# A change to a kernel

A Trainium2 kernel in raw Bass. Each change is traced through the code before it is run; then its result is given, and at the end why.

## The inputs

From the reference program:

~~~python
D_MODEL = 1024
BATCH = 1
SEQ = 1024
DEPTH = 1
CHUNK = 64
D_MIX = D_MODEL
D_A = D_MIX // 2
H_A = 4
C_A = D_A // H_A
MIX_BLOCK = 128
D_B = D_MIX - D_A
HEAD_DIM = 64
H_B = D_B // HEAD_DIM
KV_B = 2
GQA = H_B // KV_B
WINDOW = 128
WIN_CHUNKS = WINDOW // CHUNK
N_BUCKETS = 32
MAX_DISTANCE = 128
IN_WIDTH = 2 * D_A + D_B + 2 * KV_B * HEAD_DIM
D_FF = -(-8 * D_MODEL // (3 * 256)) * 256
EPS = 1e-6
NEG = -1e30
kernel_name = "hybrid_sgu_swa_sink_t5_trunk"
_drawn_inputs = setup_inputs
def setup_inputs(seed: int = 0) -> dict:
    key = jax.random.key(seed)
    ks = jax.random.split(key, 18)
    f32 = jnp.float32
    nrm = lambda k, shape, s: jax.random.normal(k, shape, f32) * s
    return {
        "x": nrm(ks[0], (BATCH, SEQ, D_MODEL), 1.0),
        "mix_norm_g": 1.0 + nrm(ks[1], (DEPTH, D_MODEL), 0.05),
        "w_in": nrm(ks[2], (DEPTH, D_MODEL, IN_WIDTH), D_MODEL ** -0.5),
        "sgu_ln_g": 1.0 + nrm(ks[3], (DEPTH, D_A), 0.05),
        "sgu_ln_b": nrm(ks[4], (DEPTH, D_A), 0.02),
        "sgu_w": nrm(ks[5], (DEPTH, H_A, MIX_BLOCK, MIX_BLOCK), MIX_BLOCK ** -0.5),
        "sgu_b": 1.0 + nrm(ks[6], (DEPTH, H_A, MIX_BLOCK), 0.1),
        "sinks": nrm(ks[7], (DEPTH, H_B), 0.5),
        "rel_bias": nrm(ks[8], (N_BUCKETS, H_B), 0.5),
        "group_norm_g": 1.0 + nrm(ks[9], (DEPTH, D_MIX), 0.05),
        "w_out": nrm(ks[10], (DEPTH, D_MIX, D_MODEL), D_MIX ** -0.5),
        "ffn_norm_g": 1.0 + nrm(ks[11], (DEPTH, D_MODEL), 0.05),
        "w_gate": nrm(ks[12], (DEPTH, D_MODEL, D_FF), D_MODEL ** -0.5),
        "w_up": nrm(ks[13], (DEPTH, D_MODEL, D_FF), D_MODEL ** -0.5),
        "w_down": nrm(ks[14], (DEPTH, D_FF, D_MODEL), D_FF ** -0.5),
        "final_norm_g": 1.0 + nrm(ks[15], (D_MODEL,), 0.05),
    }
def setup_inputs(seed=0):
    import zlib
    import numpy as np
    out = dict(_drawn_inputs(seed))
    spreads = {}
    factors = {'sgu_ln_g': 11.454, 'sgu_ln_b': 27.865, 'sinks': 46.696, 'sgu_b': 3.105}
    for name, (base, spread) in spreads.items():
        noise = np.random.default_rng([zlib.crc32(name.encode()), seed]).standard_normal(out[name].shape)
        drawn = base * np.exp(spread * noise) if base else spread * noise
        out[name] = __import__('jax').numpy.asarray(drawn.astype(out[name].dtype))
    for name, factor in factors.items():
        out[name] = (out[name] * factor).astype(out[name].dtype)
    return out
~~~

## The kernel

This version passes the check below. Parts that the changes do not touch are left out, as marked.

~~~python
import concourse.bass as bass
from concourse import mybir
from contextlib import ExitStack
def bucket_runs(chunk, window, n_buckets, max_distance):
    nb = n_buckets // 2
    exact = nb // 2
    assert max_distance == exact * 2 ** ((nb - exact) // 2)
    def bucket(rel):
        n = abs(rel)
        far = n if n < exact else min(exact + (n * n // (exact * exact)).bit_length() - 1, nb - 1)
        return (nb if rel > 0 else 0) + far
    runs = []
    for at, rel in enumerate(range(1 - window, chunk)):
# ... lines 14 to 18 left out
def hybrid_trunk_layer(nc, x, xT, mix_gT, w_in, sgu_ln_g, sgu_ln_b, sgu_w, sgu_b, sinks, rel_bias,
# ... lines 20 to 22 left out
    P = 128
    ROWS, D = x.shape
# ... lines 25 to 27 left out
    HA = sgu_w.shape[0]
# ... lines 29 to 41 left out
    C = 512
    HT = T // 2
    assert T == 8 and K == 8 and HA == 4 and G == 4 and D == 2 * C and DA == C
    BASE = -(-(nc.sbuf_usable_end - nc.sbuf_bytes_remaining) // 64) * 64
    def at(name, kb, shape, dtype=F32):
        n = 4
        for s in shape[1:]:
            n *= s
        offset = BASE + int(kb * 1024)
        assert offset + n <= nc.sbuf_usable_end, name
        return nc.alloc_sbuf_tensor_at(name, shape, dtype, offset=offset)
# ... lines 53 to 71 left out
    sgu_wT, Bc = at("sgu_wT", 202, [P, HA, P]), at("Bc", 204, [P, HA, P])
    NV = K + 2 * HA
    vecs, ones = at("vecs", 206, [NV, P]), at("ones", 206.5, [P, P])
    PR = ("P1", "P2", "P6", "P5", "P7", "P3", "P4")
    D_AT = {"D2": (64, 72, 176), "D1": (80, 88, 88), "D3": (0, 16, 16), "D4": (32, 48, 48)}
# ... lines 77 to 80 left out
    GP, U, V = at("GP", 168, [P, 4, C]), at("U", 40, [P, 4, C]), at("V", 56, [P, 4, C])
    W = [at("W0", 190, [P, C]), at("W1", 30, [P, C])]
    s1 = [at(f"s1_{i}", 112 + 2 * i, [P, 4, P]) for i in range(4)]
    s2 = [at(f"s2_{i}", 120 + 2 * i, [P, 4, P]) for i in range(4)]
    stg = [at(f"stg{i}", 160 + 2 * i, [P, 4, P]) for i in range(4)]
    stg_x = [at(f"stg_x{k}", 160 + 2 * k, [P, C]) for k in range(4)]
    wA_hi = [at(f"wA_hi{i}", 96 + 4 * i, [P, 4, P], F32R) for i in range(4)]
    wA_raw = [at(f"wA_raw{i}", 98 + 4 * i, [P, 4, P]) for i in range(4)]
    wA_lo = [at(f"wA_lo{i}", 98 + 4 * i, [P, 4, P], F32R) for i in range(4)]
# ... lines 90 to 97 stand in the diff
    S = at("S", 16, [P, KV, 2, 2, WIN])
    pT = at("pT", 8, [P, 2, C])
    yb = [at(f"yb{s}", a, [P, 2, G, P], F32R) for s, a in enumerate((12, 20))]
    yb_raw = at("yb_raw", 24, [P, G, P])
    yb_sq, yb_sum4 = at("yb_sq", 184, [P, G, P]), at("yb_sum4", 206, [P, P])
# ... lines 103 to 109 stand in the diff
    x2_sq_last = at("x2_sq_last", 16, [P, D])
    QT = HT
    B11 = at("B11", 128, [P, QT, 2, 4, P], F32R)
# ... lines 113 to 119 left out
    COMBO_HI.update(B11=B11[:, :, 0], B21=B21[:, :, 0])
    COMBO_LO.update(B11=B11[:, :, 1], B21=B21[:, :, 1])
# ... lines 122 to 133 left out
    WQ = C // 2
# ... lines 135 to 165 left out
    x2_dram = nc.dram_tensor("x2_rows", [T, P, D], F32, kind="Internal")
    a_dram = {n: nc.dram_tensor(f"act_{n}", [IT, P, C], F32, kind="Internal") for n in ("A11", "A12", "A22", "S1", "S2", "S3", "S4")}
    wT_dram = nc.dram_tensor("w_down_T", [IT, 4, P, C], F32, kind="Internal")
    xt = x.rearrange("(t p) d -> t p d", p=P)
    assert tuple(xT.shape) == (2, K, P, C) and tuple(mix_gT.shape) == (P, K)
# ... lines 171 to 177 left out
    ITEMS = ["k", "v"]
    UNITS = [(c, h) for c in ITEMS for h in range(2)]
    IN_A = {"P1": (0, 0), "P2": (0, 1), "P7": (1, 0), "P3": (0, 1), "P4": (1, 1)}
# ... lines 181 to 202 stand in the diff
        return 4 * ADDED.index(p) + i + 1
    def corner_at(p, i):
        return 4 + 4 * CORNERS.index(p) + CORNER_ORDER[p].index(i) + 1
# ... lines 206 to 209 left out
    IDX = {(p, m): 2 * n + m for n, p in enumerate(PR) for m in range(2)}
    NP = 2 * len(PR)
# ... lines 212 to 216 left out
    def out_at(r, n):
        return OUT.index((r, n)) + 1
    H2_BANK = {(r, kh): 7 for r in range(T) for kh in range(2)}
# ... lines 220 to 224 left out
    DOWN_BANK.update(P6=DOWN_BANK["P1"], P7=DOWN_BANK["P1"], P4=DOWN_BANK["P1"], P5=DOWN_BANK["P2"], P3=DOWN_BANK["P2"])
    DOWN_A = {"P1": "A11", "P2": "A12", "P3": "S4", "P4": "A22", "P5": "S1", "P6": "S2", "P7": "S3"}
    DOWN_T = {"P5": 1, "P6": 3, "P7": 0, "P4": 2}
# ... lines 228 to 238 left out
    def done_at(i, p, m):
        return IN_PRODUCTS + NP * i + IDX[p, m] + 1
    WARM = 15
    ROOT_BANK, MIX_BANK = (2, 7), (3, 4)
    STORES = [[slice(0, D)]] * (T - 1) + [[slice(0, C), slice(C, D)]]
    with ExitStack() as ctx:
        ps = ctx.enter_context(nc.psum_tensor("ps", [P, 8, C], F32))
        def sem(name):
            return ctx.enter_context(nc.semaphore(name))
        ident_set, ident_ready, consts_ready, zero_ready = (sem(n) for n in ("ident_set", "ident_ready", "consts_ready", "zero_ready"))
        wv0_in, rel_in, setup_in, ffng_in, fin_in = (
            sem(n) for n in ("wv0_in", "rel_in", "setup_in", "ffng_in", "fin_in"))
        bias_out, bias_in, rel_built = sem("bias_out"), sem("bias_in"), sem("rel_built")
        setup_T, gains_ready, wT_copied, wT_ready, rowsum_done, Bc_ready, sinks_ready = (
            sem(n) for n in ("setup_T", "gains_ready", "wT_copied", "wT_ready", "rowsum_done", "Bc_ready", "sinks_ready"))
        x_in = [sem(f"x_in{s}") for s in range(4)]
        x_sq, x_mse, x_rstd, rstd_T, roots_ready, hT_hi_ready, hT_ready = (
            sem(n) for n in ("x_sq", "x_mse", "x_rstd", "rstd_T", "roots_ready", "hT_hi_ready", "hT_ready"))
        block_in = [sem(f"block_in{k}") for k in range(K)]
        LOADED = [16 if k == 0 else 32 for k in range(K)]
        wv_hi_ready, wv_split = sem("wv_hi_ready"), sem("wv_split")
        va_done, v_ready, v_bn, v_stats, v_mse, v_rstd, vn_ready = (
            sem(n) for n in ("va_done", "v_ready", "v_bn", "v_stats", "v_mse", "v_rstd", "vn_ready"))
# ... lines 262 to 268 stand in the diff
        vwin_T, vwin_ready = sem("vwin_T"), sem("vwin_ready")
        logits_done, s_added, s_max, negm_ready, sinkd_ready, p_ready, sinke_ready, den_ready, rden_ready, pn_ready = (
            sem(n) for n in ("logits_done", "s_added", "s_max", "negm_ready", "sinkd_ready", "p_ready", "sinke_ready",
                             "den_ready", "rden_ready", "pn_ready"))
        p_T, pT_ready, pv_done, ybraw_ready, yb_hi_ready, yb_ready, yb_squared, yb_summed, yb_halved, yb_T, yb_totalled, msB_ready, rB_ready = (
            sem(n) for n in ("p_T", "pT_ready", "pv_done", "ybraw_ready", "yb_hi_ready", "yb_ready", "yb_squared", "yb_summed", "yb_halved", "yb_T", "yb_totalled",
                             "msB_ready", "rB_ready"))
        wo_hi_ready, wo_split = sem("wo_hi_ready"), sem("wo_split")
        x2_stored = [sem(f"x2_stored{s}") for s in range(3)]
        out_done, out_added, x2_sq, ms2_ready, rstd2_ready, x2n_ready, h2_T, h2_ready = (
            sem(n) for n in ("out_done", "out_added", "x2_sq", "ms2_ready", "rstd2_ready", "x2n_ready", "h2_T",
                             "h2_ready"))
        A11_in, A12_in, A2_in = ([sem(f"{n}_in{m}") for m in range(2)] for n in ("A11", "A12", "A2"))
        w_hi_ready, w_split, w_summed = sem("w_hi_ready"), sem("w_split"), sem("w_summed")
        T2_raw, T4_raw, combo_raw, combo_hi, combo_ready = (sem(n) for n in ("T2_raw", "T4_raw", "combo_raw", "combo_hi", "combo_ready"))
        prod_done, copied, c_summed, silu_done, a_ready, a_summed = (
            sem(n) for n in ("prod_done", "copied", "c_summed", "silu_done", "a_ready", "a_summed"))
        A11_out = [sem(f"A11_out{n}") for n in range(2)]
        A22_out, A12_S_out = sem("A22_out"), sem("A12_S_out")
        wd_in, wd_summed, wd_out = sem("wd_in"), sem("wd_summed"), sem("wd_out")
        y_in, step_hi, step_split, step_done, prod_out, y_added = (
            sem(n) for n in ("y_in", "step_hi", "step_split", "step_done", "prod_out", "y_added"))
        half_sq, half_mse = sem("half_sq"), sem("half_mse")
        x2n_half = sem("x2n_half")
# ... lines 293 to 295 left out
        def _(sp):
# ... lines 297 to 306 left out
            def in_block(dst, i, f, kh, done):
                c, ks = 2 * (i % 2) + f, slice(4 * kh, 4 * kh + 4)
                if i >= 2:
                    sp.dma_start(dst[:], w_in_k[:, ks, c * P:(c + 1) * P]).then_inc(done, 16)
                    return
                for g in range(KV):
                    col = 2 * DA + g * G * DH + c * DH
                    sp.dma_start(dst[:].rearrange("p k (g d) -> p k g d", g=KV)[:, :, g, :], w_in_k[:, ks, col:col + DH]).then_inc(done, 16)
            def woA_load(m):
                sp.dma_start(raw[m % 2][:], w_out[m * P:(m + 1) * P, :]).then_inc(raw_in[m % 2], 16)
# ... lines 317 to 356 left out
            sp.wait_ge(w_split, 2)
            for i in range(4):
                in_block(s1[i], i, 1, 0, slot_in[8 + i])
                in_block(stg[i], i, 1, 1, slot_in[8 + i])
            for i in range(4):
                sp.wait_ge(prod_done, 2 if i < 2 else 4)
                in_block(wB_raw[i], i, 0, 1, slot_in[4 + i])
            for k in range(4):
                sp.wait_ge(w_summed, k + 1)
                sp.dma_start(D_raw["D3"][:, k, :], xT[0, 4 + k]).then_inc(block_in[k], 16)
                sp.dma_start(stg_x[k][:], xT[0, k]).then_inc(block_in[k], 16)
# ... lines 368 to 405 stand in the diff
            def weights(i, block, m, extra=False):
                kh, f = {"A11": (0, 0), "A12": (1, 0), "A21": (0, 1), "A22": (1, 1)}[block]
                src = w_gu[m][:, 4 * kh:4 * kh + 4, (2 * i + f) * P:(2 * i + f + 1) * P]
                if extra:
                    sp.dma_start(A11x[m][:], src).then_inc(A12_in[m], 16)
                elif block == "A11":
                    if i:
                        sp.wait_ge(prod_done, done_at(i - 1, "P1", m))
                    sp.dma_start(w_r["P1", m][:], src).then_inc(A11_in[m], 16)
                elif block == "A12":
                    if i:
                        sp.wait_ge(prod_done, done_at(i - 1, "P2", m))
                    sp.dma_start(w_r["P2", m][:], src).then_inc(A12_in[m], 16)
                elif block == "A21":
                    if i:
                        sp.wait_ge(w_summed, summed_at(i - 1, "S3", m))
                    sp.dma_start(A21s[m][:], src).then_inc(A2_in[m], 16)
                else:
                    if i:
                        sp.wait_ge(w_split, split_at(i - 1, "P4", m))
                    sp.dma_start(A22s[m][:], src).then_inc(A2_in[m], 16)
# ... lines 427 to 471 left out
            def wd_load(n):
# ... lines 473 to 475 left out
                for f in range(2):
                    src = w_down_f[2 * i + f].rearrange("p (h n) -> p h n", h=2)[:, :, q * WQ:(q + 1) * WQ]
                    sp.dma_start(wd[:, 2 * f:2 * f + 2, :], src).then_inc(wd_in, 16)
            def wd_store(n):
                i, q = n // 2, n % 2
                sp.wait_ge(wd_summed, 4 * n + 4)
                dst = wT_dram.ap()[i].rearrange("t p n -> p t n")[:, :, q * WQ:(q + 1) * WQ]
                sp.dma_start(dst, wd[:]).then_inc(wd_out, 16)
            def step_load(s):
# ... lines 485 to 489 left out
                if p in DOWN_W:
                    f, h = DOWN_W[p]
                    src = w_down_f[2 * j + f][:, h * C:(h + 1) * C]
                else:
                    src = wT_dram.ap()[j, DOWN_T[p]]
# ... lines 495 to 564 left out
        def _(pool):
# ... lines 566 to 600 left out
            combine = nc.gpsimd.tensor_tensor
# ... lines 602 to 610 left out
            for i in range(4):
                pool.wait_ge(slot_in[i], 2 * BLOCK[i])
                pool.wait_ge(w_summed, i + 1)
                combine(s2[i][:], s1[i][:], s2[i][:], ALU.subtract).then_inc(w_summed, 1)
            for k in range(4):
                pool.wait_ge(d_scaled, D_SCALED["D3"] + 2 * k + 2)
                combine(D_raw["D3"][:, k], D_raw["D3"][:, k], stg_x[k][:], ALU.subtract).then_inc(d_summed, 1)
            for k in range(4):
                pool.wait_ge(d_scaled, D_SCALED["D4"] + k + 1)
                combine(D_raw["D4"][:, k], D_raw["D4"][:, k], D_raw["D2"][:, k], ALU.subtract).then_inc(d_summed, 1)
            def gate(g):
                h, half = GATES[g]
                if g == 0:
                    pool.wait_ge(ya_mixed, 2 * HA)
                pool.wait_ge(u_ready, g + 1)
                slot = vn[:, h, HT * half:HT * half + HT].rearrange("p t n -> p (t n)")
                combine(slot, slot, GATE_U[g], ALU.mult).then_inc(ya_gated, 1)
            def ya_sum(n):
                dst, src, squared = YA_SUMS[n]
                pool.wait_ge(ya_squared, squared)
                if n:
                    pool.wait_ge(ya_summed, n)
                combine(V[:, dst], V[:, dst], V[:, src], ALU.add).then_inc(ya_summed, 1)
            def rootA(half):
                cs = slice(HT * half, HT * half + HT)
                pool.wait_ge(ssqA_ready, half + 1)
                root(ssqA[:, cs], msA[:, cs], rA[:, cs], DA, msA_ready, rA_ready, half + 1)
# ... lines 638 to 650 stand in the diff
            ya_sum(1)
            gate(4)
            gate(5)
# ... lines 654 to 660 left out
            def w_sum(i, n, m):
                sub = nc.gpsimd.tensor_tensor
                if n == "S1":
# ... lines 664 to 666 left out
                    sub(w_r["P5", m][:], A21s[m][:], A22s[m][:], ALU.add).then_inc(w_summed, 1)
                elif n == "S2":
# ... lines 669 to 673 left out
                    pool.wait_ge(w_summed, summed_at(i, "S1", m))
# ... lines 675 to 760 left out
        def _(pe):
# ... lines 762 to 814 left out
            def unit(j):
                c, half = UNITS[j]
                pe.wait_ge(w_split, ITEMS.index(c) + 1)
                if j >= 2:
                    pe.wait_ge(c_out, j - 1)
# ... lines 820 to 824 left out
            IN_ROWS.update({p: (D_hi[n][:], D_lo[n][:]) for p, n in (("P6", "D2"), ("P5", "D1"), ("P7", "D3"), ("P4", "D4"))})
            def in_product(p, i):
                pe.wait_ge(w_split, in_split_at(p, i))
                if p == "P1":
                    if i < 2:
                        pe.wait_ge(c_out, 3 + i)
                    else:
                        pe.wait_ge(roots_ready, i - 1)
                elif p == "P2":
                    if i < 2:
                        pe.wait_ge(v_ready, T)
                    else:
                        pe.wait_ge(c_summed, added_at("P2", i - 2))
                elif p == "P6":
                    pe.wait_ge(combo_ready, 4)
                    pe.wait_ge(copied, copied_at("P1", i))
                elif p == "P5":
                    pe.wait_ge(combo_ready, 8)
# ... lines 843 to 861 stand in the diff
                    last = split_mm(ps[:, in_bank(p, i), :], (hi[:, k], lo[:, k]), (rows[0][:, k], rows[1][:, k]), k == 0 and not onto, k == 3, onto)
                last.then_inc(prod_done, 1)
            def spatial(m):
                h, half = m // 2, m % 2
                pe.wait_ge(vn_ready, T)
                if m >= 2:
                    pe.wait_ge(ya_mixed, m - 1)
# ... lines 869 to 873 left out
            def ya_totals(half):
                slot, summed = YA_TOTAL_AT[half]
                pe.wait_ge(ya_summed, summed)
                if half == 0:
                    pe.wait_ge(c_out, corner_at("P4", 3))
                else:
                    pe.wait_ge(ssqA_ready, 1)
                for t in range(HT):
                    last = nc.tensor.transpose(ps[:, 7, t * P:(t + 1) * P], V[:, slot, t * P:(t + 1) * P], ident[:])
# ... lines 883 to 961 left out
            for i in IN_ORDER["P4"][:3]:
                in_product("P4", i)
            probs_T(0, 0)
            in_product("P4", IN_ORDER["P4"][3])
# ... lines 966 to 969 left out
            def out_unit(r, n):
# ... lines 971 to 974 left out
                else:
                    pe.wait_ge(c_out, corner_at("P4", u))
                if n < 2:
# ... lines 978 to 984 stand in the diff
                    pe.wait_ge(yb_ready, r + 1)
                    lhs = [yb[r % 2][:, hl] for hl in range(2)]
                    rhs = (woB_hi, woB_lo)
                cs = slice(h * C, (h + 1) * C)
                for k in range(4):
                    if n == 2 and r == 0:
                        pe.wait_ge(wo_split, HA + k + 1)
                    last = split_mm(ps[:, u % 3, :], (lhs[0][:, k, :], lhs[1][:, k, :]), (rhs[0][:, k, cs], rhs[1][:, k, cs]), k == 0, k == 3)
                last.then_inc(out_done, 1)
            def h2_transposed(r, kh):
                if r == T - 1 and kh == 0:
# ... lines 996 to 998 left out
                if r == T - 2 and kh:
                    pe.wait_ge(out_added, out_at(T - 2, 3))
                elif r == T - 1:
                    pe.wait_ge(out_added, out_at(T - 1, 2 + kh))
                elif r or kh:
                    pe.wait_ge(h2_ready, 2 * r + kh)
# ... lines 1005 to 1041 left out
            def product(i, p, m):
# ... lines 1043 to 1077 left out
                dst = ps[:, bank(i, p, m), :].rearrange("p (t n) -> p t n", n=P)
# ... lines 1079 to 1119 left out
        def _(act_e):
# ... lines 1121 to 1172 left out
            def in_weight_hi(p, i):
                if p == "P1":
                    act_e.wait_ge(slot_in[i], 2 * BLOCK[i])
                elif p == "P2":
                    act_e.wait_ge(slot_in[4 + i], BLOCK[i])
                    act_e.wait_ge(prod_done, 2 if i < 2 else 4)
                elif p == "P6":
                    act_e.wait_ge(w_summed, 4 + i + 1)
                    act_e.wait_ge(prod_done, in_at("P1", i))
# ... lines 1182 to 1197 stand in the diff
                    act_e.wait_ge(d_summed, k + 1)
                else:
                    act_e.wait_ge(block_in[k if n == "D3" else 4 + k], LOADED[k if n == "D3" else 4 + k] + {"D2": 32, "D3": 80, "D4": 48}[n])
# ... lines 1201 to 1204 left out
            def d_to_hi(n, k):
                if n == "D1":
                    act_e.wait_ge(d_scaled, D_SCALED["D1"] + k + 1)
                else:
                    act_e.wait_ge(d_summed, 4 + k + 1 if n == "D2" else 8 + k + 1 if n == "D3" else 12 + k + 1)
                actv(D_hi[n][:, k], D_raw[n][:, k], ACT.Copy).then_inc(combo_hi, 1)
            def product_copy(p, i):
                act_e.wait_ge(prod_done, in_at(p, i))
                if p == "P1":
                    act_e.wait_ge(d_summed, i + 1)
                dst = {"P1": GP, "P6": U, "P5": V}[p]
                actv(dst[:, i], ps[:, in_bank(p, i), :], ACT.Copy).then_inc(copied, 1)
            def u_gelu(g):
                act_e.wait_ge(c_out, corner_at(CORNERS[g // 2], 2 + g % 2))
                actv(GATE_U[g], GATE_U[g], ACT.Gelu_apprx_tanh).then_inc(u_ready, 1)
            def ya_slot(g):
                h, half = GATES[g]
                return vn[:, h, HT * half:HT * half + HT]
# ... lines 1223 to 1233 stand in the diff
                if g == 0:
                    act_e.wait_ge(c_out, corner_at("P7", 1))
                elif g >= 4:
                    act_e.wait_ge(ya_summed, g - 3)
                actv(V[:, SQUARE_TO[g]], ya_slot(g).rearrange("p t n -> p (t n)"), ACT.Square).then_inc(ya_squared, 1)
# ... lines 1239 to 1241 left out
            def woA_piece(m):
                act_e.wait_ge(raw_in[m % 2], 32 + 16 * (m // 2))
                if m == 0:
                    act_e.wait_ge(gains_ready, 1)
                    act_e.wait_ge(prod_done, in_at("P6", 3))
                    act_e.wait_ge(d_summed, 16)
                actv(woA_hi[:, m, :], raw[m % 2][:], ACT.Copy, scale=grp_g[:, m:m + 1]).then_inc(wo_hi_ready, 1)
            for i in range(4):
                in_weight_hi("P1", i)
# ... lines 1251 to 1262 left out
            in_weight_hi("P6", 0)
            d_scale("D3", 0)
            product_copy("P1", 2)
            in_weight_hi("P6", 1)
            d_scale("D3", 1)
            d_scale("D3", 2)
            in_weight_hi("P6", 2)
            product_copy("P1", 3)
            d_scale("D3", 3)
            in_weight_hi("P6", 3)
            in_weight_hi("P5", 0)
            d_scale("D4", 0)
            d_scale("D4", 1)
            d_to_hi("D3", 0)
            in_weight_hi("P5", 1)
            d_scale("D4", 2)
            d_scale("D4", 3)
            d_to_hi("D3", 1)
            in_weight_hi("P5", 2)
            d_to_hi("D3", 2)
            d_to_hi("D3", 3)
# ... lines 1284 to 1330 stand in the diff
            def probabilities(r):
                act_e.wait_ge(negm_ready, r + 1)
                for g in range(KV):
# ... lines 1334 to 1358 left out
            def yb_square(r):
# ... lines 1360 to 1362 left out
                else:
                    act_e.wait_ge(c_out, corner_at("P3", 3))
# ... lines 1365 to 1369 left out
            def woB_piece(t):
                act_e.wait_ge(block_in[t], LOADED[t] + 80 + 32)
                if t == 0:
                    act_e.wait_ge(prod_done, in_at("P4", 1))
                elif t == 2:
                    act_e.wait_ge(ya_gated, 6)
                actv(woB_hi[:, t, :], woB_raw[t][:], ACT.Copy, scale=grp_g[:, HA + t:HA + t + 1]).then_inc(wo_hi_ready, 1)
# ... lines 1377 to 1379 left out
                    act_e.wait_ge(h2_T, 2 * r)
                actv((x2n if r < T - 1 else x2_sq_last)[:], xr[r % 3][:], ACT.Square, accum_out=ssq2[:, r:r + 1]).then_inc(x2_sq, 1)
            def h2_split(r, kh):
# ... lines 1383 to 1388 stand in the diff
                else:
                    dst = B22_raw[:, r - HT] if kh else T23_raw[:, r - HT, 1]
                    actv(dst.rearrange(flat), src, ACT.Copy).then_inc(combo_raw, 1)
# ... lines 1392 to 1401 left out
            def weight_hi(i, p, m):
# ... lines 1403 to 1412 left out
                else:
                    act_e.wait_ge(w_summed, summed_at(i, {"P5": "S1", "P6": "S2", "P7": "S3", "P3": "S4"}[p], m))
                    if i == 0 and p == "P3":
                        act_e.wait_ge(x2n_ready, T)
                src = A22s[m] if p == "P4" else w_r[p, m]
# ... lines 1418 to 1438 stand in the diff
            woB_piece(2)
            for r in range(T):
                if r + 1 < T:
# ... lines 1442 to 1447 stand in the diff
                    probs_to_sbuf(r + 1, 1)
                    if r:
                        h2_split(r - 1, 0)
# ... lines 1451 to 1474 left out
            def copy_product(i, n):
# ... lines 1476 to 1479 left out
                if n == 0:
                    dst = G1
                    if i:
                        act_e.wait_ge(a_ready, 4 * i - 3)
                elif n == 1:
                    dst = U1[i % 2]
# ... lines 1486 to 1491 left out
                elif n == 2:
                    dst = G2
                    if i:
                        act_e.wait_ge(a_ready, 4 * i - 1)
                elif n == 3:
                    dst = U2
                    if i:
                        act_e.wait_ge(A12_S_out, 80 * i)
                elif n == 4:
                    dst = G5
                    if i:
                        act_e.wait_ge(a_ready, 4 * i)
                else:
                    dst = U5
# ... lines 1506 to 1607 left out
        def _(dve):
# ... lines 1609 to 1630 left out
            def woA_piece(m):
                dve.wait_ge(wo_hi_ready, m + 1)
                if m == 0:
                    dve.wait_ge(prod_done, in_at("P5", 3))
                stt(woA_lo[:, m, :], raw[m % 2][:], grp_g[:, m:m + 1], woA_hi[:, m, :].bitcast(F32), ALU.mult, ALU.subtract).then_inc(wo_split, 1)
# ... lines 1636 to 1674 left out
            def evict(j):
# ... lines 1676 to 1678 left out
                rows = slice(CH + half * C, CH + (half + 1) * C)
                if j == 0:
                    dve.wait_ge(zero_ready, 3)
# ... lines 1682 to 1689 stand in the diff
                if n == "D1":
                    dve.wait_ge(d_summed, 4 + k + 1)
                tt(D_lo[n][:, k], D_raw[n][:, k], D_hi[n][:, k].bitcast(F32), ALU.subtract).then_inc(combo_ready, 1)
            def ya_mix(m):
                h, half = m // 2, m % 2
                dve.wait_ge(mix_done, m + 1)
                if m == 0:
                    dve.wait_ge(Bc_ready, 1)
                stt(vn[:, h, HT * half:HT * half + HT], ps[:, MIX_BANK[m % 2], :].rearrange("p (t n) -> p t n", n=P), ln_g[:, h:h + 1],
# ... lines 1699 to 1709 stand in the diff
                if p == "P4":
                    dve.wait_ge(prod_done, in_at(p, i))
                    src = ps[:, in_bank(p, i), :]
                else:
                    dve.wait_ge(c_summed, added_at(p, i))
                    src = {"P2": GP, "P7": V, "P3": U}[p][:, i]
                if i < 2:
                    if p == "P2" and i == 0:
                        dve.wait_ge(prod_done, in_at("P6", 3))
                    if p == "P7" and i == 0:
                        dve.wait_ge(ya_gated, 2)
                    chunks = "p (c q) -> p c q"
                    stt(qT[half][:, :, 2 * i + f, :], src.rearrange(chunks, q=CH), SCALE, roots[half][:].rearrange(chunks, q=CH), ALU.mult, ALU.mult).then_inc(c_out, 1)
                else:
                    tt(GATE_U[2 * CORNERS.index(p) + i - 2], src, roots[half][:], ALU.mult).then_inc(c_out, 1)
# ... lines 1725 to 1731 stand in the diff
                nc.vector.tensor_reduce(ssqA[:, HT * half:HT * half + HT], ps[:, 7, :].rearrange("p (t n) -> p t n", n=P), AX.X, ALU.add).then_inc(ssqA_ready, 1)
            evict(0)
            for i in range(4):
                in_weight_lo("P1", i)
# ... lines 1736 to 1740 left out
            in_weight_lo("P2", 0)
            in_weight_lo("P2", 1)
# ... lines 1743 to 1745 left out
            in_weight_lo("P2", 2)
            in_weight_lo("P2", 3)
# ... lines 1748 to 1750 left out
            in_weight_lo("P6", 0)
            in_weight_lo("P6", 1)
            product_add("P2", 0)
            d_to_lo("D1", 2)
            d_to_lo("D1", 3)
            product_add("P2", 1)
            ya_mix(4)
            ya_mix(5)
            in_weight_lo("P6", 2)
            product_add("P2", 2)
            corner("P2", 2)
            in_weight_lo("P6", 3)
            in_weight_lo("P5", 0)
            product_add("P2", 3)
            corner("P2", 3)
            ya_mix(6)
            ya_mix(7)
            for i in range(1, 4):
                in_weight_lo("P5", i)
            for k in range(4):
# ... lines 1771 to 1804 stand in the diff
            in_weight_lo("P4", 2)
            def add_bias(r):
                if r == 0:
# ... lines 1808 to 1812 left out
                for g in range(KV):
                    last = tt(S[:, g].rearrange("p c a j -> p c (a j)"), ps[:, 3 + g, :].rearrange("p (c n) -> p c n", c=2),
                              bias[:, g].rearrange("p a j -> p (a j)").unsqueeze(1).to_broadcast([P, 2, 2 * WIN]), ALU.add)
# ... lines 1816 to 1822 left out
            def maxima(r):
# ... lines 1824 to 1827 left out
                tt(sink_d, neg_m, neg_sink, ALU.subtract).then_inc(sinkd_ready, 1)
# ... lines 1829 to 1870 left out
            def h2_lo(r, kh):
                flat = "p k n -> p (k n)"
                if r < HT:
                    dve.wait_ge(combo_raw, 2 * r + kh + 1)
                    hi, lo = ((B11, B21)[kh][:, r, hl].rearrange(flat) for hl in range(2))
# ... lines 1876 to 1889 left out
            def h2_T3(r):
                T3 = T23_raw[:, r - HT, 1].rearrange("p k n -> p (k n)")
                dve.wait_ge(combo_raw, 2 * r + 2)
                tt(T3, ps[:, H2_BANK[r, 1], :], T3, ALU.subtract).then_inc(h2_ready, 1)
            def T2_to_lo(t):
                flat = "p k n -> p (k n)"
                dve.wait_ge(combo_hi, D_SPLIT + t + 1)
                dve.wait_ge(T4_raw, t + 1)
                tt(T23_lo[:, t, 0].rearrange(flat), T23_raw[:, t, 0].rearrange(flat), COMBO_HI["T2"][:, t].rearrange(flat).bitcast(F32),
                   ALU.subtract).then_inc(combo_ready, 1)
            def combo_to_lo(n):
                c = "p t k n -> p t (k n)"
                dve.wait_ge(combo_hi, D_SPLIT + HT + COMBOS.index(n) + 1)
                tt(COMBO_LO[n].rearrange(c), COMBO_RAW[n].rearrange(c), COMBO_HI[n].rearrange(c).bitcast(F32), ALU.subtract).then_inc(combo_ready, 1)
            def weight_lo(i, p, m):
                dve.wait_ge(w_hi_ready, split_at(i, p, m))
                if p == "P1" and i:
                    dve.wait_ge(w_summed, summed_at(i, "S3", m))
                elif p == "P2":
                    dve.wait_ge(w_summed, summed_at(i, "S4", m))
                elif p == "P5":
                    dve.wait_ge(w_summed, summed_at(i, "S2", m))
                elif p == "P6":
                    dve.wait_ge(w_summed, summed_at(i, "S4", m))
# ... lines 1914 to 1938 stand in the diff
            normal_probs(1)
            add_out(0, 1)
            add_out(1, 0)
            woB_piece(1)
            for r in range(T):
# ... lines 1944 to 1949 left out
                if r == 0:
                    ya_total_sums(1)
# ... lines 1952 to 1963 left out
                if r + 2 < T:
                    normal_probs(r + 2)
# ... lines 1966 to 1971 stand in the diff
                if r == T - 3:
                    weight_lo(0, "P1", 0)
# ... lines 1974 to 1980 left out
            def sum_product(i, n):
                g, m = n // 2, n % 2
                dst = ((G1, U1[i % 2]), (G5, U5), (G2, U2))[g][m]
                p = ("P2", "P7", "P3")[g]
                dve.wait_ge(prod_done, done_at(i, p, m))
                dve.wait_ge(copied, IN_COPIES + 6 * i + (1, 5, 3)[g] + m)
                tt(dst[:], ps[:, bank(i, p, m), :], dst[:], ALU.add).then_inc(c_summed, 1)
            def gate(i, n):
                dve.wait_ge(silu_done, 4 * i + n + 1)
                if n < 3:
                    u = (U1[i % 2], U5, U2)[n]
                    dve.wait_ge(c_summed, IN_ADDS + 6 * i + 2 * n + 2)
# ... lines 1993 to 2124 left out
~~~

## The check

Each version is built for the chip and then run in the instruction-level simulator with its race detector on. The run must end, and the outputs must be finite and agree with the reference within bounds. A version can fail by a data race, a semaphore race, a deadlock, NaN or inf, wrong values, a read of memory that it has not written, or a refusal by the build. The simulator fills memory that was never written with NaN and refuses most reads of bytes that still belong to an earlier tile.

## Change 1, to the kernel above

~~~diff
--- before.py
+++ after.py
@@ -90,8 +90,7 @@
     wB_hi = [at(f"wB_hi{i}", 128 + 4 * i, [P, 4, P], F32R) for i in range(4)]
     wB_raw = [at(f"wB_raw{i}", 130 + 4 * i, [P, 4, P]) for i in range(4)]
     wB_lo = [at(f"wB_lo{i}", 130 + 4 * i, [P, 4, P], F32R) for i in range(4)]
-    w4_raw = [at(f"w4_raw{i}", 20 + 2 * i, [P, 4, P]) for i in range(2)]
-    w4_lo = [at(f"w4_lo{i}", 20 + 2 * i, [P, 4, P], F32R) for i in range(2)]
+    s2_lo = [at(f"s2_lo{i}", 120 + 2 * i, [P, 4, P], F32R) for i in range(4)]
     qT = [at("qT0", 168, [P, NCH // 2, G, CH]), at("qT1", 176, [P, NCH // 2, G, CH])]
     V2 = at("V2", 0, [P, NCH, KV, DH])
     bias = at("bias", 188, [P, KV, 2, WIN])
@@ -103,7 +102,7 @@
     ya = at("ya", 96, [P, T, 2, HA, P], F32R)
     woA_hi, woA_lo = at("woA_hi", 64, [P, HA, D], F32R), at("woA_lo", 80, [P, HA, D], F32R)
     woB_hi, woB_lo = at("woB_hi", 32, [P, G, D], F32R), at("woB_lo", 48, [P, G, D], F32R)
-    woB_raw = [at(f"woB_raw{j}", 144 + 4 * j, [P, D]) for j in range(4)]
+    woB_raw = [at(f"woB_raw{j}", 128 + 4 * j, [P, D]) for j in range(4)]
     xr = [at(f"xr{s}", a, [P, D]) for s, a in enumerate((160, 164, 26))]
     x2n = at("x2n", 196.25, [P, D])
     ffn_gB = at("ffn_gB", 202, [P, D])
@@ -181,22 +180,22 @@
     IN_BANK_A, IN_BANK_B = (0, 1, 2, 7), (5, 6)
     IN_ORDER = {p: (2, 3, 0, 1) if p == "P4" else (0, 1, 2, 3) for p in PR}
     CORNER_ORDER = {p: (2, 3, 0, 1) if p in ("P2", "P4") else (0, 1, 2, 3) for p in PR}
-    IN_SPLITS = {p: (0, 2, 1, 3) if p == "P4" else (0, 1, 2, 3) for p in PR}
     BLOCK = (32, 32, 16, 16)
-    IN_SLOT = tuple(4 * b for b in BLOCK) + tuple((3 if i < 2 else 2) * b for i, b in enumerate(BLOCK)) + tuple((2 if i < 2 else 3) * b for i, b in enumerate(BLOCK))
+    IN_SLOT = tuple(n * b for n in (4, 2, 3) for b in BLOCK)
     D_SCALED, D_SPLITS = {"D2": 0, "D1": 4, "D3": 8, "D4": 16}, ("D2", "D1", "D3", "D4")
-    COPIED, ADDED, CORNERS = ("P1", "P6", "P5"), ("P2", "P7", "P3"), ("P2", "P7", "P3", "P4")
+    COPIED, ADDED, CORNERS = ("P1", "P6", "P5"), ("P2", "P5", "P7", "P3"), ("P2", "P7", "P3", "P4")
     CORNER = {"P2": (0, 1), "P7": (1, 0), "P3": (0, 0), "P4": (1, 1)}
     GATES = ((0, 1), (2, 1), (1, 0), (3, 0), (0, 0), (2, 0), (1, 1), (3, 1))
     GATE_U = (GP[:, 2], GP[:, 3], V[:, 2], V[:, 3], U[:, 2], U[:, 3], W[0][:], W[1][:])
     SQUARE_TO = (1, 0, 2, 3, 0, 3, 0, 3)
     YA_SUMS = ((1, 0, 2), (2, 3, 4), (2, 0, 5), (2, 3, 6), (1, 0, 7), (1, 3, 8))
+    YA_ROWS = (2, 3, 4, 5, 0, 1, 6, 7)
     YA_TOTAL_AT = ((2, 4), (1, 6))
-    IN_PRODUCTS, W_SPLITS, W_SUMS, D_SPLIT, IN_COPIES, IN_ADDS = 32, 30, 16, 16, 12, 12
+    IN_PRODUCTS, W_SPLITS, W_SUMS, D_SPLIT, IN_COPIES, IN_ADDS = 32, 30, 16, 16, 12, 16
     def in_at(p, i):
         return 4 + 4 * PR.index(p) + IN_ORDER[p].index(i) + 1
     def in_split_at(p, i):
-        return 2 + 4 * PR.index(p) + IN_SPLITS[p].index(i) + 1
+        return 2 + 4 * PR.index(p) + i + 1
     def copied_at(p, i):
         return 4 * COPIED.index(p) + i + 1
     def added_at(p, i):
@@ -262,7 +261,7 @@
         raw_in = [sem(f"raw_in{s}") for s in range(2)]
         slot_in = [sem(f"slot_in{n}") for n in range(NSLOT)]
         d_scaled, d_summed = sem("d_scaled"), sem("d_summed")
-        uv_added, c_out = sem("uv_added"), sem("c_out")
+        c_out = sem("c_out")
         mix_done, ya_mixed, u_ready, ya_gated, ya_hi_ready, ya_ready, ya_total, ya_squared, ya_summed, ssqA_ready, msA_ready, rA_ready = (
             sem(n) for n in ("mix_done", "ya_mixed", "u_ready", "ya_gated", "ya_hi_ready", "ya_ready", "ya_total", "ya_squared", "ya_summed",
                              "ssqA_ready", "msA_ready", "rA_ready"))
@@ -368,38 +367,31 @@
             sp.wait_ge(prod_done, in_at("P1", 3))
             for k in range(4):
                 sp.dma_start(D_raw["D4"][:, k, :], xT[1, 4 + k]).then_inc(block_in[4 + k], 16)
-            sp.wait_ge(ya_mixed, 2 * HA)
-            sp.dma_start(ffn_gB[:], ffn_norm_g.partition_broadcast(P)).then_inc(ffng_in, 16)
             for i in range(4):
+                sp.wait_ge(w_split, in_split_at("P5", i))
+                in_block(s1[i], i, 0, 1, slot_in[8 + i])
                 sp.wait_ge(prod_done, in_at("P6", i))
                 in_block(wA_raw[i], i, 1, 0, slot_in[i])
                 sp.wait_ge(d_summed, 8 + i + 1)
                 in_block(stg[i], i, 0, 0, slot_in[i])
             for i in range(4):
-                sp.wait_ge(prod_done, in_at("P5", i))
-                in_block(wB_raw[i], i, 0, 1, slot_in[4 + i])
-                if i == 1:
-                    sp.wait_ge(w_summed, 10)
-                    woA_load(0)
-            sp.wait_ge(w_summed, 12)
-            woA_load(1)
+                sp.wait_ge(w_summed, 8 + i + 1)
+                in_block(s2[i], i, 1, 1, slot_in[4 + i])
+            for m in range(2):
+                sp.wait_ge(w_summed, 12 + 2 * m + 2)
+                woA_load(m)
+            sp.wait_ge(ya_mixed, 2 * HA)
+            sp.dma_start(ffn_gB[:], ffn_norm_g.partition_broadcast(P)).then_inc(ffng_in, 16)
             for m in range(2, 4):
                 sp.wait_ge(wo_split, m - 1)
                 woA_load(m)
-            sp.wait_ge(prod_done, in_at("P7", 3))
-            for i in range(2, 4):
-                in_block(w4_raw[i - 2], i, 1, 1, slot_in[8 + i])
-            for i in range(2):
-                sp.wait_ge(prod_done, in_at("P3", i))
-                in_block(wB_raw[i], i, 1, 1, slot_in[4 + i])
             for i in range(2):
                 sp.wait_ge(wo_split, 3 + i)
                 sp.dma_start(xr[i][:], xt[i]).then_inc(x_in[i], 16)
             sp.wait_ge(prod_done, in_at("P3", 3))
             sp.dma_start(xr[2][:], xt[2]).then_inc(x_in[2], 16)
-            for n, t in enumerate((0, 2, 1, 3)):
-                sp.wait_ge(ya_ready, 5 + n)
-                sp.wait_ge(ya_squared, 5 + n)
+            for t in IN_ORDER["P4"]:
+                sp.wait_ge(prod_done, in_at("P4", t))
                 for g in range(KV):
                     row = DA + (g * G + t) * DH
                     sp.dma_start(woB_raw[t][g * DH:(g + 1) * DH, :], w_out[row:row + DH, :]).then_inc(block_in[t], 16)
@@ -638,13 +630,11 @@
             gate(0)
             gate(1)
             for i in range(4):
+                pool.wait_ge(slot_in[8 + i], 3 * BLOCK[i])
+                combine(s1[i][:], s1[i][:], s2[i][:], ALU.subtract).then_inc(w_summed, 1)
+            for i in range(4):
                 pool.wait_ge(slot_in[i], 4 * BLOCK[i])
                 combine(wA_raw[i][:], stg[i][:], wA_raw[i][:], ALU.subtract).then_inc(w_summed, 1)
-            for i in range(4):
-                pool.wait_ge(copied, copied_at("P5", i))
-                combine(U[:, i], U[:, i], V[:, i], ALU.add).then_inc(uv_added, 1)
-                pool.wait_ge(slot_in[4 + i], 2 * BLOCK[i])
-                combine(wB_raw[i][:], wB_raw[i][:], s2[i][:], ALU.subtract).then_inc(w_summed, 1)
             ya_sum(0)
             gate(2)
             gate(3)
@@ -843,19 +833,19 @@
                     if i < 2:
                         pe.wait_ge(c_summed, added_at("P2", i + 2))
                     else:
-                        pe.wait_ge(copied, copied_at("P5", i - 2))
+                        pe.wait_ge(c_summed, added_at("P5", i - 2))
                 elif p == "P7":
                     pe.wait_ge(combo_ready, 12)
                     pe.wait_ge(copied, copied_at("P6", i))
                 elif p == "P3":
                     if i < 2:
-                        pe.wait_ge(copied, copied_at("P5", i + 2))
+                        pe.wait_ge(c_summed, added_at("P5", i + 2))
                     else:
                         pe.wait_ge(c_summed, added_at("P3", i - 2))
                 else:
                     pe.wait_ge(combo_ready, 16)
                     pe.wait_ge(c_summed, added_at("P7", i))
-                hi, lo = (wA_hi[i], wA_lo[i]) if p in ("P1", "P6", "P7") else (wB_hi[i], w4_lo[i - 2] if p == "P4" and i >= 2 else wB_lo[i])
+                hi, lo = (wA_hi[i], wA_lo[i]) if p in ("P1", "P6", "P7") else (wB_hi[i], (s2_lo if p == "P4" else wB_lo)[i])
                 onto = p in ("P6", "P7", "P4")
                 rows = IN_ROWS[p]
                 for k in range(4):
@@ -978,7 +968,7 @@
                     if u == 0:
                         pe.wait_ge(wo_split, HA)
                     if r % HT == 0:
-                        pe.wait_ge(ya_ready, 8 if r else 6)
+                        pe.wait_ge(ya_ready, 8 if r else 4)
                     lhs = [ya[:, r, hl] for hl in range(2)]
                     rhs = (woA_hi, woA_lo)
                 else:
@@ -1182,16 +1172,15 @@
                 elif p == "P5":
                     act_e.wait_ge(prod_done, in_at("P2", i))
                 elif p == "P7":
+                    act_e.wait_ge(w_summed, 12 + i + 1)
+                elif p == "P3":
                     act_e.wait_ge(w_summed, 8 + i + 1)
-                elif p == "P3":
-                    act_e.wait_ge(w_summed, 12 + i + 1)
-                elif i < 2:
-                    act_e.wait_ge(slot_in[4 + i], 3 * BLOCK[i])
-                else:
-                    act_e.wait_ge(slot_in[8 + i], 3 * BLOCK[i])
+                    act_e.wait_ge(prod_done, in_at("P5", i))
+                else:
+                    act_e.wait_ge(slot_in[4 + i], 2 * BLOCK[i])
                     act_e.wait_ge(prod_done, in_at("P3", i))
                 hi = (wA_hi if p in ("P1", "P6", "P7") else wB_hi)[i]
-                src = s2[i] if p == "P6" else s1[i] if p == "P5" else w4_raw[i - 2] if p == "P4" and i >= 2 else (wA_raw if p in ("P1", "P7") else wB_raw)[i]
+                src = {"P1": wA_raw, "P2": wB_raw, "P6": s2, "P5": s1, "P7": wA_raw, "P3": s1, "P4": s2}[p][i]
                 actv(hi[:], src[:], ACT.Copy).then_inc(w_hi_ready, 1)
             def d_scale(n, k):
                 if n == "D1":
@@ -1223,11 +1212,10 @@
             def ya_hi_rows(g):
                 h, half = GATES[g]
                 act_e.wait_ge(ya_gated, g + 1)
-                if g == 0:
-                    act_e.wait_ge(w_summed, 16)
-                    act_e.wait_ge(w_split, in_split_at("P5", 3))
                 if g == 2:
                     act_e.wait_ge(prod_done, in_at("P7", 3))
+                if g == 0:
+                    act_e.wait_ge(prod_done, in_at("P4", 1))
                 actv(ya[:, HT * half:HT * half + HT, 0, h, :], ya_slot(g), ACT.Copy).then_inc(ya_hi_ready, 1)
             def ya_square(g):
                 act_e.wait_ge(ya_gated, g + 1)
@@ -1284,47 +1272,33 @@
             u_gelu(0)
             in_weight_hi("P5", 3)
             u_gelu(1)
-            product_copy("P6", 0)
-            d_to_hi("D4", 0)
-            product_copy("P6", 1)
-            d_to_hi("D4", 1)
-            product_copy("P6", 2)
-            d_to_hi("D4", 2)
-            in_weight_hi("P7", 0)
-            product_copy("P6", 3)
-            d_to_hi("D4", 3)
-            in_weight_hi("P7", 1)
-            product_copy("P5", 0)
-            in_weight_hi("P7", 2)
-            product_copy("P5", 1)
-            in_weight_hi("P7", 3)
-            product_copy("P5", 2)
-            in_weight_hi("P3", 0)
-            product_copy("P5", 3)
-            in_weight_hi("P3", 1)
+            for i in range(4):
+                product_copy("P6", i)
+                d_to_hi("D4", i)
+            for i in range(4):
+                product_copy("P5", i)
+                in_weight_hi("P7", i)
+            for i in range(4):
+                in_weight_hi("P3", i)
             woA_piece(0)
-            in_weight_hi("P3", 2)
             woA_piece(1)
-            in_weight_hi("P3", 3)
-            ya_hi_rows(0)
-            ya_hi_rows(1)
             ya_square(0)
             ya_square(1)
             u_gelu(2)
             u_gelu(3)
+            woA_piece(2)
             value_copy(0)
             value_copy(1)
-            woA_piece(2)
             in_weight_hi("P4", 0)
-            woA_piece(3)
             value_copy(2)
             value_copy(3)
+            in_weight_hi("P4", 1)
+            woA_piece(3)
+            ya_square(2)
             ya_hi_rows(2)
-            ya_square(2)
+            ya_square(3)
+            ya_hi_rows(3)
             in_weight_hi("P4", 2)
-            ya_hi_rows(3)
-            ya_square(3)
-            in_weight_hi("P4", 1)
             u_gelu(4)
             in_weight_hi("P4", 3)
             u_gelu(5)
@@ -1383,6 +1357,8 @@
                 flat = "p k n -> p (k n)"
                 act_e.wait_ge(h2_T, 2 * r + kh + 1)
                 src = ps[:, H2_BANK[r, kh], :]
+                if r == 0:
+                    act_e.wait_ge(*((ya_ready, 2 * HA) if kh else (wo_split, 2 * HA)))
                 if r < HT:
                     actv((B11, B21)[kh][:, r, 0].rearrange(flat), src, ACT.Copy)
                     actv(T14_raw[:, r, kh].rearrange(flat), src, ACT.Copy).then_inc(combo_raw, 1)
@@ -1418,21 +1394,19 @@
                 actv(w_h[p, m][:], src[:], ACT.Copy).then_inc(w_hi_ready, 1)
             for _half in probabilities(0):
                 pass
+            ya_square(4)
             ya_hi_rows(4)
-            ya_square(4)
+            ya_square(5)
             ya_hi_rows(5)
-            ya_square(5)
             u_gelu(6)
             u_gelu(7)
             probs_to_sbuf(0, 0)
-            ya_hi_rows(6)
-            ya_square(6)
             probs_to_sbuf(0, 1)
-            ya_hi_rows(7)
-            ya_square(7)
             woB_piece(0)
             yb_to_sbuf(0)
             yb_square(0)
+            ya_square(6)
+            ya_square(7)
             for _half in probabilities(1):
                 pass
             woB_piece(1)
@@ -1442,6 +1416,8 @@
                     probs_to_sbuf(r + 1, 0)
                 if r == 0:
                     woB_piece(3)
+                    for g in YA_ROWS[HT:]:
+                        ya_hi_rows(g)
                 if r:
                     x2_square(r - 1)
                 if r + 1 < T:
@@ -1682,8 +1658,8 @@
                 tt((kT if c == "k" else vT)[:, rows], ps[:, j % 2, :], roots[half][:], ALU.mult).then_inc(c_out, 1)
             def in_weight_lo(p, i):
                 dve.wait_ge(w_hi_ready, in_split_at(p, i))
-                hi, lo = (wA_hi[i], wA_lo[i]) if p in ("P1", "P6", "P7") else (wB_hi[i], w4_lo[i - 2] if p == "P4" and i >= 2 else wB_lo[i])
-                src = s2[i] if p == "P6" else s1[i] if p == "P5" else w4_raw[i - 2] if p == "P4" and i >= 2 else (wA_raw if p in ("P1", "P7") else wB_raw)[i]
+                hi, lo = (wA_hi[i], wA_lo[i]) if p in ("P1", "P6", "P7") else (wB_hi[i], (s2_lo if p == "P4" else wB_lo)[i])
+                src = {"P1": wA_raw, "P2": wB_raw, "P6": s2, "P5": s1, "P7": wA_raw, "P3": s1, "P4": s2}[p][i]
                 tt(lo[:], src[:], hi[:].bitcast(F32), ALU.subtract).then_inc(w_split, 1)
             def d_to_lo(n, k):
                 dve.wait_ge(combo_hi, 4 * D_SPLITS.index(n) + k + 1)
@@ -1699,11 +1675,10 @@
                     Bc[:, h, :].unsqueeze(1).to_broadcast([P, HT, P]), ALU.mult, ALU.add).then_inc(ya_mixed, 1)
             def product_add(p, i):
                 dve.wait_ge(prod_done, in_at(p, i))
-                if p == "P2":
-                    dve.wait_ge(copied, copied_at("P1", i))
-                else:
-                    dve.wait_ge(uv_added, i + 1)
-                dst = {"P2": GP, "P7": V, "P3": U}[p]
+                dve.wait_ge(copied, copied_at({"P2": "P1", "P5": "P5", "P7": "P5", "P3": "P5"}[p], i))
+                if p == "P3":
+                    dve.wait_ge(c_summed, added_at("P5", i))
+                dst = {"P2": GP, "P5": U, "P7": V, "P3": U}[p]
                 tt(dst[:, i], ps[:, in_bank(p, i), :], dst[:, i], ALU.add).then_inc(c_summed, 1)
             def corner(p, i):
                 f, half = CORNER[p]
@@ -1725,7 +1700,7 @@
             def ya_lo_rows(g):
                 h, half = GATES[g]
                 rows = slice(HT * half, HT * half + HT)
-                dve.wait_ge(ya_hi_ready, g + 1)
+                dve.wait_ge(ya_hi_ready, YA_ROWS.index(g) + 1)
                 tt(ya[:, rows, 1, h, :], vn[:, h, rows], ya[:, rows, 0, h, :].bitcast(F32), ALU.subtract).then_inc(ya_ready, 1)
             def ya_total_sums(half):
                 dve.wait_ge(ya_total, half + 1)
@@ -1771,34 +1746,38 @@
                 d_to_lo("D3", k)
             for k in range(3):
                 d_to_lo("D4", k)
-            in_weight_lo("P7", 0)
             corner("P2", 0)
             corner("P2", 1)
+            product_add("P5", 0)
             d_to_lo("D4", 3)
-            for i in range(1, 4):
-                in_weight_lo("P7", i)
+            in_weight_lo("P7", 0)
+            product_add("P5", 1)
+            in_weight_lo("P7", 1)
+            product_add("P5", 2)
+            in_weight_lo("P7", 2)
+            product_add("P5", 3)
+            in_weight_lo("P7", 3)
             in_weight_lo("P3", 0)
             in_weight_lo("P3", 1)
             product_add("P7", 0)
             corner("P7", 0)
             in_weight_lo("P3", 2)
-            woA_piece(0)
+            in_weight_lo("P3", 3)
             product_add("P7", 1)
             corner("P7", 1)
-            in_weight_lo("P3", 3)
+            woA_piece(0)
             product_add("P7", 2)
             corner("P7", 2)
-            ya_lo_rows(0)
             woA_piece(1)
             product_add("P7", 3)
             corner("P7", 3)
-            ya_lo_rows(1)
+            woA_piece(2)
             product_add("P3", 0)
             corner("P3", 0)
-            woA_piece(2)
+            in_weight_lo("P4", 0)
             product_add("P3", 1)
             corner("P3", 1)
-            in_weight_lo("P4", 0)
+            in_weight_lo("P4", 1)
             woA_piece(3)
             product_add("P3", 2)
             corner("P3", 2)
@@ -1914,25 +1893,22 @@
                 src = A22s[m] if p == "P4" else w_r[p, m]
                 tt(w_l[p, m][:], src[:], w_h[p, m][:].bitcast(F32), ALU.subtract).then_inc(w_split, 1)
             add_bias(0)
-            in_weight_lo("P4", 1)
             product_add("P3", 3)
+            corner("P3", 3)
             in_weight_lo("P4", 3)
-            corner("P3", 3)
             maxima(0)
             ya_lo_rows(2)
             corner("P4", 2)
-            ya_lo_rows(3)
             corner("P4", 3)
             normal_probs(0)
+            ya_lo_rows(3)
+            corner("P4", 0)
             ya_lo_rows(4)
-            corner("P4", 0)
             ya_lo_rows(5)
             corner("P4", 1)
-            ya_lo_rows(6)
-            ya_total_sums(0)
             add_bias(1)
             maxima(1)
-            ya_lo_rows(7)
+            ya_total_sums(0)
             yb_lo(0)
             add_out(0, 0)
             woB_piece(0)
@@ -1966,6 +1942,9 @@
                 if r and r + 1 < T:
                     h2_lo(r - 1, 1)
                 add_out(r, 3)
+                if r == 0:
+                    for g in YA_ROWS[HT:]:
+                        ya_lo_rows(g)
                 if r == T - 2:
                     T2_to_lo(0)
                     T2_to_lo(1)
~~~

### Trace

1. The hunks in order.
   - Layout: `w4_raw`/`w4_lo` (20 KB) go, `s2_lo` (120 KB, over `s2`) arrives, and `woB_raw` moves from 144 to 128 KB.
   - Tables: `IN_SPLITS` goes, `IN_SLOT` changes, "P5" joins `ADDED`, `YA_ROWS` is new, `IN_ADDS` is 16. `uv_added` is dropped.
   - SP: P3 weights load into `s1`, P4 weights into `s2`; the `woA` and `woB` loads get new waits, and the `ffn_gB` load moves, with its wait, behind `woA_load(0)` and `woA_load(1)`.
   - Pool: `s1 - s2` comes before the `wA_raw` sums, and the U add is gone.
   - PE: P5/P3 bank waits, P4 operands, `ya_ready` 4.
   - ACT: weight sources and waits, `ya_hi_rows` order, new waits in `h2_split`.
   - DVE: P5 adds, sources, reordering, and the last four `ya_lo_rows` inside r == 0.

2. Slot counts. One block adds 32 for i<2, else 16. `slot_in[8+i]` has the old s1 and stg blocks, then the new s1 block, so 3*BLOCK matches Pool. `slot_in[4+i]` has P2's `wB_raw`, then s2, so 2*BLOCK matches ACT. `slot_in[i]` reaches 4. `IN_SLOT` gives 4,2,3 in that order. The new s1 block is issued after `w_split` P5, downstream of Pool's earlier 2*BLOCK wait, so the increments of different generations do not mix.

3. Does reloading `s1[i]` overwrite P5's source? SP waits `w_split >= in_split_at("P5", i)`, for i=0 2+12+1=15. That increment is on DVE's subtraction reading s1, which itself waited for ACT's hi copy. Both reads are over. Pool's older read of s1 made P6's weights, split earlier. Closed.

4. `s2[i]` reload waits `w_summed` 9+i, which is now exactly `combine(s1, s1, s2)`. The P6 hi and lo reads precede P5's split, upstream of that combine. P4 hi waits 2*BLOCK and `prod_done` P3 i, freeing `wB_hi[i]`. `s2_lo[i]` is written in place after the hi copy and read by PE after `w_split`. These are SBUF F32R outputs of DVE, as the earlier lo tiles are.

5. `w_summed` renumbering: 9..12 is P3, 13..16 is P7. ACT P7 waits 12+i+1 and P3 waits 8+i+1 plus `prod_done` P5 i. `woA_load(0)` waits 14 and `woA_load(1)` 16, which cover the stg pairs 0/1 and 2/3. The address of `raw` is left out; the old thresholds 10 and 12 were the same P7 sums 2 and 4, so the condition is preserved.

6. Can DVE's P5 add collide with ACT in the bank? `product_copy("P5", i)` reads the bank and increments `copied`; `product_add("P5", i)` waits `copied` 8+i+1, above all four P6 copies, so U[i] exists as well. PE's next user waits on `c_summed` of P5, whose count follows both reads. The Trainium skill on PSUM says two engines on one bank and quadrant collide even for reads; this chain keeps them apart. P7 adds read V after `copied`; P3 adds also wait for `c_summed` of P5 on the same U[i]. The counts on DVE run P2 1..4, P5 5..8, P7 9..12, P3 13..16, equal to `added_at` and `IN_ADDS`.

7. Is there a cycle around P5? PE P5 2 needs DVE add P5 0, which needs ACT copy P5 0 and `corner("P2", 0/1)`, needing P6 3. ACT then does P7 hi 0, needing Pool sum 13. Pool needs SP loads gated by P5 splits, P6 products and D3 sums, all earlier. DVE's P7 lo 0 then follows, and add P5 1 needs copy P5 1, available without P5 2. P5 3 proceeds. No cycle.

8. Middle of the sequence. ACT issues P4 hi 0,1,2,3 and DVE lo 0,1,2,3, equal to the new `in_split_at`. Add P3 1 now sits behind lo P4 0, thus behind `value_copy(1)`; before the change it sat behind ACT `woA_piece(2)`, also after `value_copy(1)`. Add P3 2 now depends on `value_copy(3)`. PE's P3 products need only adds 0 and 1, so they do not close a loop. The value transposes' waits are left out.

9. Corners: the DVE order remains P2 2,3,0,1; P7 and P3 0..3; P4 2,3,0,1, matching `corner_at`. `probs_T(0,0)` precedes P4 1 on PE; DVE runs `normal_probs(0)` before `corner("P4", 1)`. No wait on the later product stands in front.

10. `ya` takes 4 KB per row, 96..128. Half 0 is g = 2,3,4,5 in rows 0..3 (96..112), overwriting wA after `prod_done` P7 3. Half 1 lies over s1/s2 at 112..128; g=0 waits `prod_done` P4 1, the last input product. ACT order 2,3,4,5,0,1,6,7 equals `YA_ROWS` and DVE uses the same. `ya_ready` 4 covers r=0..3, and 8 guards r=4.

11. Are totals stranded? ACT does squares 0..7 in order, with 6 and 7 before the loop. Pool sums 2 and 3 need 5 and 6. `ya_total_sums(0)` now follows `maxima(1)`; the bodies of maxima and the Pool tail are left out, but the printed `rootA` makes Pool wait on that total (`ssqA_ready`), and the total itself needs only Pool sums 0 to 3. `ya_total_sums(1)` is at r=0 after all squares.

12. `woB_raw[t]`, 128+4t, 4 KB, covers `wB_hi[t]` and `wB_lo[t]`. SP waits `prod_done` of P4 t in product order 2,3,0,1, after which both are dead. B11 is also 128..144: would it overwrite `woB_raw`? `h2_split(0,0)` now waits `wo_split` 8, after DVE's last raw read. The kh=1 branch waits `ya_ready` 8, matching vn still being read late. Addresses of vn, B21 and T14_raw are left out. The old `woB_raw` waits on `ya_ready` and `ya_squared` fit vn at 144..160, and only the kh=1 target would need them.

13. Could that wait hang? ACT issues the last `ya_hi_rows` in r=0 before any `h2_split`; DVE issues the matching lo rows in r=0 after `add_out(0, 3)`, which needs yb and woB pieces already started. Row 4's output is later. It closes.

14. The forecast is a pass. The riskiest new access is the late vn and `woB_raw` reads against the h2 tiles, closed by `act_e.wait_ge(*((ya_ready, 2 * HA) if kh else (wo_split, 2 * HA)))`. The remaining risk is an unprinted tile or wait in the 144..160 region.

Verdict before the run: it passes the check (chance of passing: 77 in 100).

### Result

The version passed the check. It also gave the right result on a Trainium2 chip.

## Why change 1 passed

A near version failed with a data race:

~~~text
PsumBankConflict: PSUM bank conflict (core 0): DVE READ(ps) and the earlier Activation READ(ps) both use PSUM bank 5, partitions 0-31, and nothing orders them: the earlier instruction is Activation instruction #109 and engine DVE is only synchronized with Activation instructions through #106.
Prior Instruction I-7217 : ACT Activation wait:S[prod_done]>=17 out=[dt.float32@V_105_set:[[2048, 128], [1, 512]]] in=[dt.float32@ps_set+2560:[[4096, 128], [1, 512]], 0, 1, 0] func=ActivationFunctionType.Copy  update:S[copied]++1
[cut]
~~~

From that version to this one:

~~~diff
--- before.py
+++ after.py
@@ -834,5 +834,4 @@
                         pe.wait_ge(c_summed, added_at("P2", i + 2))
                     else:
-                        pe.wait_ge(copied, copied_at("P5", i - 2))
                         pe.wait_ge(c_summed, added_at("P5", i - 2))
                 elif p == "P7":
@@ -841,5 +840,4 @@
                 elif p == "P3":
                     if i < 2:
-                        pe.wait_ge(copied, copied_at("P5", i + 2))
                         pe.wait_ge(c_summed, added_at("P5", i + 2))
                     else:
@@ -1678,5 +1676,5 @@
             def product_add(p, i):
                 dve.wait_ge(prod_done, in_at(p, i))
-                dve.wait_ge(copied, copied_at({"P2": "P1", "P5": "P6", "P7": "P5", "P3": "P6"}[p], i))
+                dve.wait_ge(copied, copied_at({"P2": "P1", "P5": "P5", "P7": "P5", "P3": "P5"}[p], i))
                 if p == "P3":
                     dve.wait_ge(c_summed, added_at("P5", i))
~~~

The easiest place to break is DVE's new `product_add("P5", i)`. It reads the PSUM bank that ACT's `product_copy("P5", i)` also reads. `prod_done` orders both engines after PE but not against each other.

The passing code keeps them apart with `dve.wait_ge(copied, copied_at({"P2": "P1", "P5": "P5", "P7": "P5", "P3": "P5"}[p], i))`. For P5 0 that is `copied` 9, incremented by the ACT copy itself.

The near version mapped P5 to "P6", so it waited only for 5. The message names an ACT read of ps offset 2560 (2560 / 512 = bank 5) under `prod_done` >= 17, which is `in_at("P5", 0)`, and says that DVE knew ACT only through #106 while this read is #109. That the DVE read was the P5 0 add is likely; its instruction text is cut.

The rule comes from the message, and the Trainium skill on PSUM agrees: two engines on one bank and quadrant collide, reads against reads included.

The same line orders the reuse of the bank. PE's `pe.wait_ge(c_summed, added_at("P5", i - 2))` now covers both readers, because the add follows the copy. The kernel before the change had no DVE P5 read: Pool added U and V in SBUF behind `copied`.

The trace in hindsight. The forecast was right. Step 6 decided it: it found the ACT copy and DVE add on one bank, took `copied` 8+i+1 as the separation, and cited the read-against-read rule. The near run failed where that wait was lower. Recounts agree: P5 split 15, `woA_load` at 14 and 16, corner order, `ya` rows of 4 KB, `woB_raw` at 128 to 144 KB. Step 2 names an earlier Pool wait for the s1 slot, but the printed Pool 2*BLOCK wait is on `slot_in[i]`, so that part rests on left-out lines. Steps 8, 11 and 12 also lean on left-out value transposes, maxima, and vn and B21 addresses; the pass settles those doubts for the checker, and the right chip result agrees.

To carry over. When a change adds a second engine's read of a PSUM bank that another engine already reads, check that its wait counts that engine's access to this very product, not to an earlier one, and that PE's reuse of the bank waits for the last reader.
